# A change to a kernel

A Trainium2 kernel in raw Bass. Each change is traced through the code before it is run; then its result is given, and at the end why.

## The inputs

From the reference program:

~~~python
D_MODEL = 2048
BATCH = 1
SEQ = 256
DEPTH = 2
HEAD_DIM = 64
A_Q_HEADS = D_MODEL // (2 * HEAD_DIM)
A_KV_HEADS = 2
A_WINDOW = 128
B_HEADS = D_MODEL // (2 * HEAD_DIM)
C_HEADS = D_MODEL // HEAD_DIM
C_PAIRS = ((128, 1), (512, 4), (2048, 16))
BLOCK = 128
D_FF = ((8 * D_MODEL // 3 + 255) // 256) * 256
N_EVEN = (DEPTH + 1) // 2
N_ODD = DEPTH // 2
EVEN_IN = (A_Q_HEADS + 2 * A_KV_HEADS + 3 * B_HEADS) * HEAD_DIM
EVEN_OUT = (A_Q_HEADS + B_HEADS) * HEAD_DIM
ODD_IN = 3 * C_HEADS * HEAD_DIM
ODD_OUT = C_HEADS * HEAD_DIM
RMS_EPS = 1e-6
kernel_name = 'hybrid_swa_sink_stickbreak_dilated'
_drawn_inputs = setup_inputs
def setup_inputs(seed: int = 0) -> dict:
    key = jax.random.key(seed)
    ks = jax.random.split(key, 15)
    def normal(k, shape, scale):
        return jax.random.normal(k, shape, jnp.float32) * scale
    out_scale = (2.0 * DEPTH) ** -0.5
    return {
        'x': normal(ks[0], (BATCH, SEQ, D_MODEL), 1.0),
        'attn_norm': 1.0 + normal(ks[1], (DEPTH, D_MODEL), 0.1),
        'ffn_norm': 1.0 + normal(ks[2], (DEPTH, D_MODEL), 0.1),
        'even_w_in': normal(ks[3], (N_EVEN, D_MODEL, EVEN_IN), D_MODEL ** -0.5),
        'even_q_norm': 1.0 + normal(ks[4], (N_EVEN, HEAD_DIM), 0.1),
        'even_k_norm': 1.0 + normal(ks[5], (N_EVEN, HEAD_DIM), 0.1),
        'even_sinks': normal(ks[6], (N_EVEN, A_Q_HEADS), 0.5),
        'even_w_out': normal(ks[7], (N_EVEN, EVEN_OUT, D_MODEL), EVEN_OUT ** -0.5 * out_scale),
        'odd_w_in': normal(ks[8], (N_ODD, D_MODEL, ODD_IN), D_MODEL ** -0.5),
        'odd_q_norm': 1.0 + normal(ks[9], (N_ODD, HEAD_DIM), 0.1),
        'odd_k_norm': 1.0 + normal(ks[10], (N_ODD, HEAD_DIM), 0.1),
        'odd_w_out': normal(ks[11], (N_ODD, ODD_OUT, D_MODEL), ODD_OUT ** -0.5 * out_scale),
        'ffn_w_gate': normal(ks[12], (DEPTH, D_MODEL, D_FF), D_MODEL ** -0.5),
        'ffn_w_up': normal(ks[13], (DEPTH, D_MODEL, D_FF), D_MODEL ** -0.5),
        'ffn_w_down': normal(ks[14], (DEPTH, D_FF, D_MODEL), D_FF ** -0.5 * out_scale),
    }
def setup_inputs(seed=0):
    import zlib
    import numpy as np
    out = dict(_drawn_inputs(seed))
    spreads = {}
    factors = {'even_q_norm': 6.21,
     'even_k_norm': 5.646,
     'even_sinks': 23.683,
     'odd_q_norm': 4.162,
     'odd_k_norm': 4.096}
    for name, (base, spread) in spreads.items():
        noise = np.random.default_rng([zlib.crc32(name.encode()), seed]).standard_normal(out[name].shape)
        drawn = base * np.exp(spread * noise) if base else spread * noise
        out[name] = __import__('jax').numpy.asarray(drawn.astype(out[name].dtype))
    for name, factor in factors.items():
        out[name] = (out[name] * factor).astype(out[name].dtype)
    return out
~~~

## The kernel

This version passes the check below. Parts that the changes do not touch are left out, as marked.

~~~python
from contextlib import ExitStack, contextmanager
import numpy as np
import concourse.bass as bass
from concourse import mybir
F32 = mybir.dt.float32
F32R = mybir.dt.float32r
ALU = mybir.AluOpType
ACT = mybir.ActivationFunctionType
AX_X = mybir.AxisListType.X
P = 128
HD = 64
GROUP = 8
NB = 512
# ... lines 14 to 20 left out
PLAIN_Q, PLAIN_K = -1, -2
S384 = 3 * P
PAIRS = GROUP // 2
FOUR = (0, 1, 2, 3)
GROUPS_A = ((4, 7, 10, 13, 16, 19, 22, 25, 28, 31, 34), (0, 1, 2, 3, None, 4, 5, 6, 7))
FIRST_B = ((38, 41, 44, 47, 50, 53), FOUR)
SLOTS24 = ((1, 5, 9, 13, 17, 21), FOUR)
class Count:
# ... lines 29 to 32 left out
    def value(self, more=0, unit=1):
        at = (self.c + more) * unit
        return at if self.i is None else self.i * (self.per * unit) + at
# ... lines 36 to 38 left out
    def turn(self, ring, more=0, plus=0, unit=1):
        at = ((self.c + more) // ring + plus) * unit
        return at if self.i is None else self.i * (self.per // ring * unit) + at
class Counts:
    def __init__(self):
        self.half = Count()
        self.chunk = Count()
        self.x = Count()
        self.xT = Count()
        self.rms = Count()
        self.norm = Count()
        self.qkT = Count()
        self.pair = Count()
        self.hT = Count()
        self.kt = Count()
        self.sets = [Count(), Count()]
    @contextmanager
    def loop(self, eng, rounds, sets=(0, 0), **per):
        known = {"half": self.half, "chunk": self.chunk, "norm": self.norm, "qkT": self.qkT, "pair": self.pair,
                 "hT": self.hT, "kt": self.kt}
        every = [(v, per.get(k, 0)) for k, v in known.items()] + list(zip(self.sets, sets))
        start = [v.c for v, _ in every]
        with eng.Fori(0, rounds) as i:
            for v, k in every:
                v.i, v.per = (i, k) if k else (None, 0)
            yield i
# ... lines 65 to 80 stand in the diff
    k = np.arange(P)[None, :]
    dist = np.concatenate([q - k, q + P - k, q - k], 1)
    in_a = (dist >= 0) & (dist < 128)
    count = (((dist >= 0) & (dist <= 128)).astype(int) + ((dist >= 0) & (dist % 4 == 0))
             + ((dist >= 0) & (dist % 16 == 0)))
    c_mask = np.where(count > 0, np.log(np.maximum(count, 1)), NEG)
    keep = np.concatenate([k > q, np.ones((P, P)), k > q], 1)
    parts = {
        "minus_dist": -np.maximum(dist, 0.0),
        "a_mask": np.where(in_a, 0.0, NEG),
        "b_keep": keep,
        "b_mask": np.where(keep > 0, 0.0, NEG),
        "ident": np.eye(P),
        "tri": np.where(q >= k, -1.0, 0.0),
        "ones": np.full((P, P), -1.0),
        "slopes": np.tile(np.concatenate([2.0 ** (-8.0 * np.arange(1, n_a + 1) / n_a),
                                          2.0 ** (-8.0 * np.arange(1, n_c + 1) / n_c)]), (P, 1)),
        "half": np.full((P, 16), -0.5),
    }
    return np.concatenate([v.astype(np.float32) for v in parts.values()], 1), \
        {n: v.shape[1] for n, v in parts.items()}, c_mask.astype(np.float32)
def decoder_kernel(nc, widths, x_in, attn_norm, ffn_norm, even_w_in, even_q_norm, even_k_norm, even_sinks,
                   even_w_out, odd_w_in, odd_q_norm, odd_k_norm, odd_w_out, w_gate, w_up, w_down,
                   consts, c_mask_in, out):
    _, SEQ, D = x_in.shape
    FF = w_gate.shape[2]
    MT = SEQ // P
# ... lines 108 to 111 left out
    NA = even_sinks.shape[1]
    NC = D // HD
    CG = NC // GROUP
    assert MT == 2 and KT == 16 and JB == 4 and NA == 2 * GROUP and FF % NB == 0
    AQ, AK = NA * HD, 2 * HD
    OFF, at = {}, 0
    for name, width in widths.items():
        OFF[name] = at
        at += width
    BIG = ("minus_dist", "a_mask", "b_keep", "b_mask", "tri", "ones")
    CONSTS = len(widths) - 1 - len(BIG) + 8 + 1
    HALVES = 4 + 8 * 8 + 2 * 4 * 8 + 3 * CG * 8 + 2 * (2 * FB * 8 + FK * 2)
    BQ = AQ + 2 * AK
    with ExitStack() as ctx:
        def sb(name, shape, dt, stack=ctx):
            return stack.enter_context(nc.sbuf_tensor(name, shape, dt))
        def sem(name):
            return ctx.enter_context(nc.semaphore(name))
# ... lines 130 to 144 left out
        q_nat = sb("q_nat", [P, MT, NB], F32)
        k_nat = sb("k_nat", [P, MT, NB], F32)
        v_nat = sb("v_nat", [P, MT, NB], F32)
        qT = sb("qT", [P, 4, SEQ], F32)
        kT = sb("kT", [P, 4, SEQ], F32)
        sq = sb("sq", [P, MT, NB], F32)
        s_buf = sb("s_buf", [P, 2, S384], F32)
        p_buf = sb("p_buf", [P, 2, S384], F32)
# ... lines 153 to 157 left out
        sinks = sb("sinks", [P, NA], F32)
# ... lines 159 to 194 left out
        qkT_done = sem("qkT_done")
# ... lines 196 to 200 left out
        pt_ready = sem("pt_ready")
        log_ready = sem("log_ready")
        mid_ready = sem("mid_ready")
        o_done = sem("o_done")
        ohi_ready = sem("ohi_ready")
# ... lines 206 to 219 left out
        sp_made = sem("sp_made")
# ... lines 221 to 228 left out
        k_dup = k_nat[:, 0, :].rearrange("p (m n) -> p m n", m=MT)
        def score_banks(j, kind):
            b0 = 0 if kind == "soft" else 2 * (j % 2)
            return work_all[:, b0:b0 + 2, 0:S384]
        def out_banks(j, kind):
            b0 = 2 if kind == "soft" else 2 * (j % 2)
            return work_all[:, b0:b0 + 2, S384:NB]
        def both(t):
            return t.unsqueeze(1).broadcast_to([P, 2, S384])
        def taken_out(eng, n):
            for free, taken in zip(acc_free, n.sets):
                if taken.past(1):
                    eng.wait_ge(free, taken.value())
        def walk(eng, e):
            n = Counts()
            e.n = n
            norm_a = e.norm_a
            def half(**what):
                e.half(**what)
                n.half.c += 1
            def evacuate(dst, acc_set):
                e.evacuate(dst, acc_set)
                n.sets[acc_set].c += 1
            def xT(gain, j, needs=None, pair=None):
                e.xT(gain, j, needs, pair)
                n.xT.c += 1
            def norm_b(t):
                e.norm_b(t)
                n.norm.c += 1
            def qkT(src, dst, gain):
# ... lines 259 to 265 stand in the diff
            def block(acc_set, src=(xT_hi, xT_lo), extra=None, first=False, added=None):
                x0 = n.xT.c // JB * JB if n.xT.c % JB else n.xT.c - JB
                for k in range(8):
                    half(src=src, kts=(2 * k, 2 * k + 1), acc_set=acc_set, start=k == 0, stop=k == 7,
                         needs=(xT_ready, x0 + k // 2 + 1) if first else None, added=added)
                    if extra:
                        extra(k)
            def residual(banks):
                e.residual(banks)
                n.x.c += 1
            def down_residual(j, behind=0):
                e.down_residual(j, behind)
                n.x.c += 1
            def rms(step):
                if 0 <= step < JB:
                    e.squares(step)
                if step == JB:
                    e.rms()
                    n.rms.c += 1
            def out_projection(gain, kind, layer_c):
                src = (oT_hi, oT_lo)
                p0 = n.pair.c // (KT) * KT
                last = KT // 2 - 2
                k = 0
                for j in range(JB):
                    for cc in range(last):
                        half(src=src, kts=(2 * cc, 2 * cc + 1), acc_set=j % 2, start=cc == 0, stop=cc == last - 1,
                             needs=(oT_ready, p0 + 2 * cc + 2))
                        if k == 0 and kind == "stick":
                            qkT(q_nat, qT, PLAIN_Q)
                            qkT(k_nat, kT, PLAIN_K)
                        attend(SLOTS24, k, kind, 3 * 4, layer_c)
                        k += 1
                    e.partial(acc[2 * (j % 2):2 * (j % 2) + 2], j)
                    n.sets[j % 2].c += 1
# ... lines 301 to 308 left out
            def feed_forward(layer):
# ... lines 310 to 314 left out
                block(0, extra=with_gate, first=True, added=x0 - 1)
                e.gate(0)
                n.sets[0].c += 1
                block(1, added=x0)
                e.up(1)
                n.sets[1].c += 1
# ... lines 321 to 323 left out
                def ff_block(j, extra=None):
                    block(0, extra=lambda k: hidden(j) if k == 2 else None)
                    e.gate(0)
                    n.sets[0].c += 1
                    block(1, extra=extra)
                    e.up(1)
                    n.sets[1].c += 1
# ... lines 331 to 333 left out
                with n.loop(eng, FB - 2, half=16, sets=(1, 1), hT=1) as j:
                    ff_block(j)
                ff_block(FB - 2, lambda k: stage(0, 0) if k == 5 else None)
                def rows(at, tiles=4, start=False):
                    for t in range(tiles):
# ... lines 339 to 341 left out
                        stage(at + t + 1, (t + 1) % 4)
                        half(down=1, stage=t, start=start and t == 0)
                rows(0, start=True)
                with n.loop(eng, FK // 4 - 2, half=8, kt=4) as j:
# ... lines 346 to 374 left out
            def with_a_queries(k):
                rms(k + 1)
                if k == 3:
                    e.evacuate_kv(1)
                    n.sets[1].c += 1
                if k == 4:
                    norm_a(k_dup)
                if k == 6:
                    norm_b(k_dup)
            block(0, extra=with_a_queries)
            evacuate(q_nat, 0)
            def layer0(t):
                if t == 0:
                    norm_a(q_nat)
                if t == 2:
                    norm_b(q_nat)
                if t == 3:
                    qkT(k_dup, kT, 1)
                    qkT(q_nat, qT, 0)
                attend(GROUPS_A, t, "soft", 0, 0, 0)
                if t == 9:
                    norm_a(q_nat)
                if t == 11:
                    norm_b(q_nat)
                if t == 16:
                    qkT(q_nat, qT, 0)
                if t == 17:
                    evacuate(q_nat, 0)
                if t == 36:
                    evacuate(v_nat, 0)
                if t == 37:
                    qkT(q_nat, qT, PLAIN_Q)
                    qkT(k_nat, kT, PLAIN_K)
                attend(FIRST_B, t, "stick", 8)
            block(1, extra=layer0)
            evacuate(q_nat, 1)
            block(0, extra=lambda k: layer0(8 + k))
            block(1, extra=lambda k: layer0(16 + k))
            evacuate(k_nat, 1)
            block(0, extra=lambda k: layer0(24 + k))
            block(1, extra=lambda k: layer0(32 + k))
            evacuate(q_nat, 1)
            block(0, extra=lambda k: layer0(40 + k))
            evacuate(k_nat, 0)
            block(1, extra=lambda k: layer0(48 + k))
            evacuate(v_nat, 1)
            out_projection(2, "stick", None)
            feed_forward(0)
            x0 = n.x.c
            def with_queries(k):
                if k == 0:
                    down_residual(3, 1)
                if k == 1:
                    xT(1, 2, x0, pair=1)
                if k == 3:
                    xT(1, 3, x0 + 1, pair=0)
                rms(k - 2)
            block(0, extra=with_queries, first=True)
            evacuate(q_nat, 0)
            block(1, extra=lambda k: norm_a(q_nat) if k == 1 else norm_b(q_nat) if k == 3 else None)
            evacuate(k_nat, 1)
            block(0, extra=lambda k: norm_a(k_nat) if k == 1 else norm_b(k_nat) if k == 3 else None)
# ... lines 437 to 465 stand in the diff
            return None
        class Steps:
            def __init__(self, begin=nothing, first_split=nothing, half=nothing, evacuate=nothing,
                         evacuate_kv=nothing, xT=nothing, norm_a=nothing, norm_b=nothing, qkT=nothing,
                         attend=nothing, partial=nothing, residual=nothing, down_residual=nothing,
                         squares=nothing, rms=nothing, gate=nothing, up=nothing, hidden=nothing, stage=nothing):
                self.n, self.begin, self.first_split = None, begin, first_split
                self.half, self.evacuate, self.evacuate_kv, self.xT = half, evacuate, evacuate_kv, xT
                self.norm_a, self.norm_b, self.qkT, self.attend = norm_a, norm_b, qkT, attend
                self.partial, self.residual, self.down_residual = partial, residual, down_residual
                self.squares, self.rms = squares, rms
                self.gate, self.up, self.hidden, self.stage = gate, up, hidden, stage
        block = ctx.enter_context(nc.Block())
        @block.sync
        def _(sp):
            n = Counts()
            def chunk(src, tiles=None):
                if n.chunk.past(RAW):
                    sp.wait_ge(lo_ready, n.chunk.value(1 - RAW, unit=2))
                s = n.chunk.slot(RAW)
                dst = raw[:, s, :]
                if tiles:
# ... lines 488 to 498 left out
            def feed_forward(layer):
                with n.loop(sp, FB, chunk=8) as j:
                    columns(w_gate[layer], bass.ds(j * NB, NB))
                    columns(w_up[layer], bass.ds(j * NB, NB))
                with n.loop(sp, FK // 4 - 1, chunk=4) as j:
# ... lines 504 to 527 left out
            sp.wait_ge(s_ready, 2 * PAIRS)
            sp.dma_start(c["a_mask"][:, :], c_mask_in).then_inc(mask_loaded, 16)
            with n.loop(sp, CG, chunk=12) as g:
# ... lines 531 to 540 left out
        @block.gpsimd
        def _(pool):
            def begin():
# ... lines 544 to 551 left out
                pool.dma_start(sinks[:, :], even_sinks[0:1, :].broadcast_to([P, NA])).then_inc(const_loaded, 16)
                pool.wait_ge(const_loaded, 16 * CONSTS)
            def rms():
                pool.wait_ge(msq_ready, e.n.rms.value(1))
                pool.tensor_tensor(rstd[:, :], msq[:, :], c["half"][:, 0:MT], ALU.pow).then_inc(rstd_ready, 1)
            def norm_b(t):
                pool.wait_ge(hsum_ready, e.n.norm.value(1))
                w = GROUP if t is k_dup else MT * GROUP
                pool.tensor_tensor(hrstd[:, 0:w], hsum[:, 0:w], c["half"][:, 0:w], ALU.pow).then_inc(hrstd_ready, 1)
            e = Steps(begin=begin, rms=rms, norm_b=norm_b)
            walk(pool, e)
        @block.scalar
        def _(act):
            def split(more):
                n = e.n
                if n.half.i is None and n.half.c + more >= HALVES:
                    return
                s, r = n.half.slot(SPLIT, more), n.half.slot(2 * RAW, more)
                act.wait_ge(raw_loaded[r // 2], n.half.turn(2 * RAW, more, plus=1, unit=16))
                if n.half.i is not None or n.half.c + more >= SPLIT:
                    act.wait_ge(half_used, n.half.value(more + 1 - SPLIT))
                act.activation(w_hi[:, s, :], raw[:, r // 2, (r % 2) * HALF:(r % 2 + 1) * HALF],
                               ACT.Copy).then_inc(hi_ready, 1)
            def begin():
# ... lines 576 to 581 stand in the diff
            def evacuate(dst, acc_set):
                n = e.n
                act.wait_ge(half_used, n.half.value())
                act.wait_ge(rstd_ready, n.rms.value())
                if dst is v_nat:
                    act.wait_ge(o_done, n.pair.value())
                elif n.qkT.past(1):
                    act.wait_ge(qkT_done, n.qkT.value())
                for m in range(MT):
                    last = act.activation(dst[:, m, :], acc[2 * acc_set + m][:, :], ACT.Copy, scale=rstd[:, m:m + 1])
                last.then_inc(acc_free[acc_set], 1)
            def evacuate_kv(acc_set):
                act.wait_ge(half_used, e.n.half.value())
                act.wait_ge(rstd_ready, 1)
                for m in range(MT):
                    for g in range(2):
                        for r in range(2):
                            act.activation(k_dup[:, m, (2 * g + r) * HD:(2 * g + r + 1) * HD],
                                           acc[2 * acc_set + m][:, g * HD:(g + 1) * HD], ACT.Copy,
                                           scale=rstd[:, m:m + 1])
                    last = act.activation(v_nat[:, m, 0:AK], acc[2 * acc_set + m][:, AK:2 * AK], ACT.Copy,
                                          scale=rstd[:, m:m + 1])
                last.then_inc(acc_free[acc_set], 1)
            def xT_high(gain, j, needs, pair):
                act.wait_ge(xT_done, e.n.xT.value(1))
                for t in range(4):
                    kt = 4 * j + t
                    last = act.activation(xT_hi[:, kt, :],
                                          xT_banks(j, pair)[t // 2][:, (t % 2) * SEQ:(t % 2 + 1) * SEQ],
                                          ACT.Copy, scale=gains[:, gain * KT + kt:gain * KT + kt + 1])
                last.then_inc(xhi_ready, 1)
            def squares(j):
# ... lines 614 to 616 left out
                else:
                    act.wait_ge(x_ready, n.x.c - JB + j + 1)
                if n.rms.c or j:
                    act.wait_ge(sumsq_ready, n.rms.c * JB + j)
                for m in range(MT):
                    waste = (t_buf, p_buf)[m][:, :, :].rearrange("p a b -> p (a b)")[:, 0:NB]
                    last = act.activation(waste, x[:, m, j * NB:(j + 1) * NB], ACT.Square,
                                          accum_out=sumsq[:, m, j:j + 1])
                last.then_inc(sumsq_ready, 1)
            def qkT(src, dst, gain):
                act.wait_ge(qkT_done, e.n.qkT.value(1))
                if e.n.qkT.c == 0 and e.n.qkT.i is None:
                    act.wait_ge(qgain_made, 1)
                banks = work[2:4] if dst is kT else work[0:2]
                if src is k_dup:
                    banks = banks[0:1]
                scale = {PLAIN_Q: HD ** -0.5, PLAIN_K: 1.0}[gain] if gain < 0 else qk_gain[:, gain:gain + 1]
                for b, bank in enumerate(banks):
                    last = act.activation(dst[:, 2 * b:2 * b + 2, :].rearrange("p a b -> p (a b)"), bank[:, :],
                                          ACT.Copy, scale=scale)
                last.then_inc(qkT_ready, 1)
            def attend(what, j, gone, kind, kt0, slope, kv):
# ... lines 639 to 648 stand in the diff
                    act.wait_ge(mid_done, pair)
                    if before is not None:
                        act.wait_ge(o_done, before)
# ... lines 652 to 659 stand in the diff
                        act.wait_ge(mid_done, before)
                    for b in range(2):
                        for m, (lo, hi) in enumerate(((0, P), (P, S384))):
                            last = act.activation(p_buf[:, b, lo:hi], s_buf[:, b, lo:hi], ACT.Exp,
                                                  bias=nmax[:, b, m:m + 1], accum_out=den[:, b, m:m + 1])
                        if kv is not None:
                            at = slope + 2 * j + b
                            last = act.activation(sink_e[:, b, :], nmax[:, b, :], ACT.Exp, bias=sinks[:, at:at + 1])
# ... lines 668 to 674 stand in the diff
                    act.activation(s_buf[:, :, :], s_buf[:, :, :], ACT.Exp, scale=-1.0).then_inc(exp_ready, 1)
                    act.wait_ge(exp_ready, k)
                    act.activation(s_buf[:, :, :], s_buf[:, :, :], ACT.Ln, bias=1.0).then_inc(log_ready, 1)
            def gate(acc_set):
                n = e.n
                act.wait_ge(half_used, n.half.value())
                act.wait_ge(rstd_ready, n.rms.value())
                if n.sets[1].past(1):
                    act.wait_ge(acc_free[1], n.sets[1].value())
                for m in range(MT):
                    last = act.activation(silu_g[:, m, :], acc[2 * acc_set + m][:, :], ACT.Silu,
                                          scale=rstd[:, m:m + 1])
                last.then_inc(acc_free[acc_set], 1)
            def hidden(j):
                act.wait_ge(hT_done, e.n.hT.value(1))
                for b in range(2):
                    last = act.activation(hT[:, bass.ds(j * 4 + 2 * b, 2), :].rearrange("p a b -> p (a b)"),
                                          work[2 + b][:, :], ACT.Copy)
                last.then_inc(hT_ready, 1)
            def stage(kt, t):
                n = e.n
                act.wait_ge(hT_ready, n.hT.value())
# ... lines 697 to 700 left out
            e = Steps(begin=begin, first_split=split, half=lambda **w: split(AHEAD), evacuate=evacuate,
                      evacuate_kv=evacuate_kv, xT=xT_high, squares=squares, qkT=qkT, attend=attend,
                      gate=gate, hidden=hidden, stage=stage)
            walk(act, e)
        @block.vector
        def _(dve):
# ... lines 707 to 734 left out
                dve.wait_ge(sumsq_ready, k * JB)
                dve.tensor_reduce(msq[:, :], sumsq[:, :, :], AX_X, ALU.add).then_inc(sum_made, 1)
                dve.wait_ge(sum_made, k)
                dve.tensor_scalar(msq[:, :], msq[:, :], 1.0 / D, EPS, ALU.mult, ALU.add).then_inc(msq_ready, 1)
            def norm_a(t):
                k = e.n.norm.value(1)
                v = heads_view(t)
                w = v.shape[1]
                sqv = sq[:, :, :].rearrange("p m n -> p (m n)")[:, 0:w * HD].rearrange("p (h d) -> p h d", d=HD)
                taken_out(dve, e.n)
                dve.tensor_tensor(sqv, v, v, ALU.mult).then_inc(sq_made, 1)
                dve.wait_ge(sq_made, k)
                dve.tensor_reduce(hsum[:, 0:w], sqv, AX_X, ALU.add).then_inc(hsum_made, 1)
                dve.wait_ge(hsum_made, k)
                dve.tensor_scalar(hsum[:, 0:w], hsum[:, 0:w], 1.0 / HD, EPS, ALU.mult, ALU.add).then_inc(hsum_ready, 1)
            def norm_b(t):
                v = heads_view(t)
                w = v.shape[1]
                dve.wait_ge(hrstd_ready, e.n.norm.value(1))
                dve.tensor_tensor(v, v, hrstd[:, 0:w].unsqueeze(2).broadcast_to([P, w, HD]),
                                  ALU.mult).then_inc(normed, 1)
            def attend(what, j, gone, kind, kt0, slope, kv):
# ... lines 757 to 763 stand in the diff
                    dve.tensor_tensor(oT_lo[:, at, :].rearrange(halves, m=MT), out_banks(j, kind),
                                      oT_hi[:, at, :].rearrange(halves, m=MT).bitcast(F32),
# ... lines 766 to 772 stand in the diff
                        dve.wait_ge(big_loaded, 16 * len(BIG))
                    dve.wait_ge(s_done, pair)
                    for b in range(2):
                        at = bass.ds(slope + 2 * j + b, 1)
                        last = dve.scalar_tensor_tensor(out=s_buf[:, b, :], in0=c["minus_dist"][:, :],
                                                        scalar=c["slopes"][:, at], in1=work[b][:, 0:S384],
                                                        op0=ALU.mult, op1=ALU.add)
                    last.then_inc(dist_added, 1)
                    if kv is None:
                        dve.wait_ge(mask_loaded, 16)
                    dve.wait_ge(dist_added, soft)
                    dve.nop(nofuse=True)
                    for b in range(2):
                        for m, (lo, hi) in enumerate(((0, P), (P, S384))):
                            last = dve.tensor_tensor_reduce(s_buf[:, b, lo:hi], s_buf[:, b, lo:hi],
                                                            c["a_mask"][:, lo:hi], 1.0, -3e38, ALU.add, ALU.max,
                                                            smax[:, b, m:m + 1])
                    last.then_inc(max_made, 1)
                    dve.wait_ge(max_made, soft)
                    if kv is None:
                        last = dve.tensor_scalar(nmax[:, :, :], smax[:, :, :], -1.0, None, ALU.mult)
                    else:
                        for b in range(2):
                            at = slope + 2 * j + b
                            last = dve.tensor_scalar(nmax[:, b, :], smax[:, b, :], sinks[:, at:at + 1], -1.0,
                                                     ALU.max, ALU.mult)
                    last.then_inc(s_ready, 1)
                if (what, kind) == ("scale", "soft"):
                    dve.wait_ge(p_made, soft)
                    if kv is not None:
                        dve.tensor_tensor(den[:, :, :], den[:, :, :], sink_e[:, :, :], ALU.add).then_inc(den_made, 1)
                        dve.wait_ge(den_made, pair)
                    dve.reciprocal(rden[:, :, :], den[:, :, :]).then_inc(rden_made, 1)
                    dve.wait_ge(rden_made, soft)
                    for b in range(2):
                        for m, (lo, hi) in enumerate(((0, P), (P, S384))):
# ... lines 809 to 817 stand in the diff
                    dve.tensor_tensor(t_buf[:, :, :], t_buf[:, :, :], both(c["b_keep"][:, :]),
                                      ALU.mult).then_inc(mid_ready, 1)
            def partial(banks, j):
                n = e.n
                dve.wait_ge(half_used, n.half.value())
                dve.wait_ge(sumsq_ready, n.rms.value(unit=JB))
                for m in range(MT):
                    xs = x[:, m, j * NB:(j + 1) * NB]
                    last = dve.tensor_tensor(xs, banks[m][:, :], xs, ALU.add)
                last.then_inc(acc_free[j % 2], 1)
            def residual(banks):
                n = e.n
                j = n.x.c % JB
                dve.wait_ge(half_used, n.half.value())
                for s in range(2):
                    dve.wait_ge(acc_free[s], n.sets[s].value())
                for m in range(MT):
                    xs = x[:, m, j * NB:(j + 1) * NB]
                    last = dve.tensor_tensor(xs, banks[m][:, :], xs, ALU.add)
                last.then_inc(x_ready, 1)
            def down_residual(j, behind):
                n = e.n
                final = n.x.c >= 3 * JB
                halves = n.x.c // (2 * JB) * 2 + j // 2
                dve.wait_ge(sumsq_ready, n.rms.value(unit=JB))
                for m in range(MT):
                    at = MT * (j % 2) + m
                    if at < 2 * MT - 1:
                        dve.wait_ge(sums_done, halves * (2 * MT - 1) + at + 1)
# ... lines 847 to 854 left out
            def up(acc_set):
                n = e.n
                dve.wait_ge(half_used, n.half.value())
                dve.wait_ge(acc_free[0], n.sets[0].value())
# ... lines 859 to 869 left out
            e = Steps(first_split=first_split, half=lambda **w: split(AHEAD - 1), evacuate_kv=evacuate_kv, xT=xT_low,
                      rms=rms, norm_a=norm_a, norm_b=norm_b, attend=attend, partial=partial,
                      residual=residual, down_residual=down_residual, up=up, stage=stage)
            walk(dve, e)
        @block.tensor
        def _(pe):
            def begin():
                pe.wait_ge(gain_loaded, 16 * 3)
                pe.transpose(work[3][:, 0:4 * KT], s_buf[0:4 * KT, 0, 0:P],
# ... lines 879 to 883 left out
            def half(src=None, kts=None, acc_set=None, start=False, stop=False, width=NB, needs=None,
# ... lines 885 to 888 left out
                if down is None:
                    if start and n.sets[acc_set].past(1):
                        pe.wait_ge(acc_free[acc_set], n.sets[acc_set].value())
# ... lines 892 to 901 left out
                else:
                    if down == 0:
                        pe.wait_ge(slo_ready, n.kt.value(-staged_since))
                    if start:
                        pe.wait_ge(acc_free[down], n.sets[down].value())
# ... lines 907 to 917 left out
            def four_by_two(src, banks, tiles=4):
                for t in range(tiles):
                    for m in range(MT):
                        at = (t % 2) * SEQ + m * P
                        last = pe.transpose(banks[t // 2][:, at:at + P], src(m, t), ident[:, :])
# ... lines 923 to 935 left out
            def qkT(src, dst, gain):
# ... lines 937 to 939 left out
                else:
                    pe.wait_ge(normed, n.norm.value())
# ... lines 942 to 946 left out
            def hidden(j):
                n = e.n
                pe.wait_ge(acc_free[1], n.sets[1].value())
# ... lines 950 to 952 left out
            def attend(what, j, gone, kind, kt0, slope, kv):
# ... lines 954 to 956 left out
                if what == "pv":
                    pe.wait_ge(pt_ready, pair)
                    if n.pair.past(1) or j:
                        pe.wait_ge(oT_ready, n.pair.value(j))
                    pt, o = t_buf if kind == "soft" else p_buf, out_banks(j, kind)
                    for k, m, first, stop in ((0, 1, True, False), (0, 0, True, True), (1, 1, False, True)):
                        for b in range(2):
                            h = 2 * (j % 4) + b if kv is None else j // 4
                            last = pe.matmul(o[rows[b], m, :], v_nat[:, k, h * HD:(h + 1) * HD],
                                             pt[:, b, (k + m) * P:(k + m + 1) * P], start=first, stop=stop)
                    last.then_inc(o_done, 1)
                if (what, kind) == ("mid", "soft"):
                    pe.wait_ge(mid_ready, pair)
                    if n.pair.past(1) or j:
                        pe.wait_ge(pt_ready, n.pair.value(j))
                    if n.pair.past(1) or gone:
                        pe.wait_ge(oT_ready, n.pair.value(gone))
                    for b in range(2):
                        for k in range(3):
                            last = pe.transpose(work[2 + b][:, k * P:(k + 1) * P], p_buf[:, b, k * P:(k + 1) * P],
                                                ident[:, :])
                    last.then_inc(mid_done, 1)
                if (what, kind) == ("mid", "stick"):
                    pe.wait_ge(mid_ready, pair)
                    pe.wait_ge(oT_ready, n.pair.value(gone))
                    banks = score_banks(j, kind)
                    for b in range(2):
                        pe.matmul(banks[:, b, :], c["tri"][:, :], t_buf[:, b, :], start=False, stop=False,
                                  skip_group_check=True)
                        last = pe.matmul(banks[:, b, P:SEQ], c["ones"][:, :], t_buf[:, b, SEQ:S384], start=False,
                                         stop=True, skip_group_check=True)
                    last.then_inc(mid_done, 1)
                if what == "qk" and j == 0:
                    pe.wait_ge(qkT_ready, n.qkT.value())
                    taken_out(pe, n)
                if (what, kind) == ("qk", "soft"):
                    key = j if kv is None else j // 4
                    for m, (lo, hi) in ((1, (P, S384)), (0, (0, P))):
                        for b in range(2):
                            last = pe.matmul(work[b][:, lo:hi], qT[rows[b], j % 4, m * P:(m + 1) * P],
                                             kT[rows[b], key, 0:hi - lo], start=True, stop=True)
                    last.then_inc(s_done, 1)
                if (what, kind) == ("qk", "stick"):
                    banks = score_banks(j, kind)
                    for b in range(2):
                        pe.matmul(banks[:, b, 0:SEQ], kT[rows[b], j, 0:P], qT[rows[b], j, :], start=True, stop=False,
                                  skip_group_check=True)
                    for b in range(2):
                        last = pe.matmul(banks[:, b, SEQ:S384], kT[rows[b], j, P:SEQ], qT[rows[b], j, P:SEQ],
                                         start=False, stop=False, skip_group_check=True)
                    last.then_inc(s_done, 1)
            e = Steps(begin=begin, half=half, xT=xT, qkT=qkT, hidden=hidden, attend=attend)
            walk(pe, e)
_INS = ['x', 'attn_norm', 'ffn_norm', 'even_w_in', 'even_q_norm', 'even_k_norm', 'even_sinks', 'even_w_out',
        'odd_w_in', 'odd_q_norm', 'odd_k_norm', 'odd_w_out', 'ffn_w_gate', 'ffn_w_up', 'ffn_w_down']
def kernel(**inputs):
    import numpy as _np
    import concourse.bacc as _bacc
# ... lines 1015 to 1019 left out
    for name, a in [(name, inputs[name]) for name in _INS] + [('consts', consts), ('c_mask', c_mask)]:
        a = _np.ascontiguousarray(a)
        arrays[f"in_{name}_dram"] = a
        args.append(nc.dram_tensor(f"in_{name}_dram", a.shape, _mybir.dt.from_np(a.dtype), kind="ExternalInput").ap())
    args.append(nc.dram_tensor("out_0_dram", inputs['x'].shape, _mybir.dt.float32, kind="ExternalOutput").ap())
# ... lines 1025 to 1027 left out
~~~

## The check

Each version is built for the chip and then run in the instruction-level simulator with its race detector on. The run must end, and the outputs must be finite and agree with the reference within bounds. A version can fail by a data race, a semaphore race, a deadlock, NaN or inf, wrong values, a read of memory that it has not written, or a refusal by the build. The simulator fills memory that was never written with NaN and refuses most reads of bytes that still belong to an earlier tile.

## Change 1, to the kernel above

~~~diff
--- before.py
+++ after.py
@@ -65,16 +65,17 @@
             for (v, k), c in zip(every, start):
                 assert v.c == c + k, (v.c, c, k)
                 v.i, v.c, v.per = None, c + rounds * k, 0
-def steps_at(slots, k):
+def steps_at(slots, k, kind):
     at, pairs = slots
     out = []
     for i, t in enumerate(at):
         qk, mid, pv = (pairs[v] if 0 <= v < len(pairs) else None for v in (i, i - 1, i - 2))
         gone = sum(v is not None for v in pairs[:max(i - 2, 0)])
         if t == k:
-            out += [("mid", mid, gone), ("pv", pv, gone), ("qk", qk, gone)]
+            last = [("qk", qk, gone), ("hi", pv, gone)]
+            out += [("mid", mid, gone), ("pv", pv, gone)] + (last if kind == "stick" else last[::-1])
         if t + 1 == k:
-            out += [("scale", qk, gone), ("evac", pv, gone)]
+            out += [("scale", qk, gone), ("lo", pv, gone)]
     return [step for step in out if step[1] is not None]
 def make_constants(n_a, n_c):
     q = np.arange(P)[:, None]
@@ -259,7 +260,7 @@
                 e.qkT(src, dst, gain)
                 n.qkT.c += 1
             def attend(slots, k, kind, kt0, layer_c=None, kv=None):
-                for what, j, gone in steps_at(slots, k):
+                for what, j, gone in steps_at(slots, k, kind):
                     e.attend(what, j, gone, kind, kt0, layer_c, kv)
                 if k == slots[0][-1] + 1:
                     n.pair.c += sum(v is not None for v in slots[1])
@@ -437,29 +438,25 @@
             evacuate(v_nat, 0)
             qkT(q_nat, qT, 2)
             qkT(k_nat, kT, 3)
-            with n.loop(eng, CG - 1, half=24, norm=2, qkT=2, pair=PAIRS, sets=(2, 1)) as g:
+            def group(g, b):
                 slope0 = g * GROUP + NA
-                block(0, extra=lambda k: attend(SLOTS24, k, "soft", g * 4, slope0))
-                evacuate(q_nat, 0)
-                def c2(k):
-                    attend(SLOTS24, k + 8, "soft", g * 4, slope0)
-                    if k == 1:
-                        norm_a(q_nat)
-                    if k == 3:
-                        norm_b(q_nat)
-                block(1, extra=c2)
-                evacuate(k_nat, 1)
-                def c3(k):
-                    attend(SLOTS24, k + 16, "soft", g * 4, slope0)
-                    if k == 1:
-                        norm_a(k_nat)
-                    if k == 3:
-                        norm_b(k_nat)
-                    if k == 5:
+                def at(t):
+                    attend(SLOTS24, t, "soft", g * 4, slope0)
+                    if t in (11, 19):
+                        norm_a(q_nat if t == 11 else k_nat)
+                    if t in (14, 22):
+                        norm_b(q_nat if t == 14 else k_nat)
+                    if t == 21:
                         qkT(q_nat, qT, 2)
-                block(0, extra=c3)
-                evacuate(v_nat, 0)
+                block(b, extra=at)
+                evacuate(q_nat, b)
+                block(1 - b, extra=lambda k: at(8 + k))
+                evacuate(k_nat, 1 - b)
+                block(b, extra=lambda k: at(16 + k))
+                evacuate(v_nat, b)
                 qkT(k_nat, kT, 3)
+            for g in range(CG - 1):
+                group(g, (g + 1) % 2)
             out_projection(3, "soft", NA + (CG - 1) * GROUP)
             feed_forward(1)
         def nothing(*args, **named):
@@ -576,6 +573,7 @@
                 for r, g in ((0, attn_norm), (2 * KT, ffn_norm)):
                     act.dma_start(s_buf[r:r + 2 * KT, 0, 0:P],
                                   g.rearrange("l (t p) -> (l t) p", p=P)).then_inc(gain_loaded, 16)
+                act.preload_act_table_set("natural_log_exp_and_others")
                 act.wait_ge(gainT_done, 1)
                 act.activation(gains[:, :], work[3][:, 0:4 * KT], ACT.Copy).then_inc(gains_ready, 1)
                 act.wait_ge(gains_ready, 1)
@@ -639,10 +637,8 @@
                 n = e.n
                 pair = n.pair.value(j + 1)
                 before = n.pair.value(j) if n.pair.past(1) or j else None
-                if what == "evac":
+                if what == "hi":
                     act.wait_ge(o_done, pair)
-                    if kind == "stick" and j + 2 < PAIRS:
-                        act.wait_ge(sp_made, pair + 2 - NA // 2)
                     dst = oT_hi[:, bass.ds(kt0 + j, 1), :].rearrange("p a (m q) -> p (a m) q", m=MT)
                     act.activation(dst, out_banks(j, kind), ACT.Copy).then_inc(ohi_ready, 1)
                 if (what, kind) == ("mid", "soft"):
@@ -652,8 +648,7 @@
                     act.activation(t_buf[:, :, :], work_all[:, 2:4, 0:S384], ACT.Copy).then_inc(pt_ready, 1)
                 if (what, kind) == ("mid", "stick"):
                     act.wait_ge(s_ready, pair)
-                    act.wait_ge(o_done, before)
-                    act.activation(p_buf[:, :, :], s_buf[:, :, :], ACT.Exp).then_inc(pt_ready, 1)
+                    act.activation(p_buf[:, :, :], p_buf[:, :, :], ACT.Exp).then_inc(pt_ready, 1)
                 if (what, kind) == ("qk", "soft"):
                     act.wait_ge(s_ready, pair)
                     if before is not None:
@@ -668,7 +663,7 @@
                     last.then_inc(p_made, 1)
                 if (what, kind) == ("qk", "stick"):
                     act.wait_ge(s_done, pair)
-                    act.wait_ge(pt_ready, before)
+                    act.wait_ge(mid_ready, before)
                     k = pair - NA // 2
                     act.activation(s_buf[:, :, :], score_banks(j, kind), ACT.Abs).then_inc(abs_ready, 1)
                     act.wait_ge(abs_ready, k)
@@ -757,7 +752,7 @@
                 n = e.n
                 pair = n.pair.value(j + 1)
                 soft = pair if kv is not None else pair - NA // 2
-                if what == "evac":
+                if what == "lo":
                     dve.wait_ge(ohi_ready, pair)
                     at = bass.ds(kt0 + j, 1)
                     halves = "p a (m q) -> p (a m) q"
@@ -766,7 +761,8 @@
                                       ALU.subtract).then_inc(oT_ready, 1)
                 if (what, kind) == ("mid", "stick"):
                     dve.wait_ge(mid_done, pair)
-                    dve.tensor_tensor(s_buf[:, :, :], score_banks(j, kind), both(c["b_mask"][:, :]),
+                    dve.wait_ge(o_done, n.pair.value(j))
+                    dve.tensor_tensor(p_buf[:, :, :], score_banks(j, kind), both(c["b_mask"][:, :]),
                                       ALU.add).then_inc(s_ready, 1)
                 if (what, kind) == ("qk", "soft"):
                     if kv == 0 and j == 0:
@@ -809,9 +805,11 @@
                             last = dve.tensor_scalar(p_buf[:, b, lo:hi], p_buf[:, b, lo:hi], rden[:, b, m:m + 1],
                                                      None, ALU.mult)
                     last.then_inc(mid_ready, 1)
-                if (what, kind) == ("qk", "stick"):
+                if (what, kind) == ("scale", "stick"):
                     stick = pair - NA // 2
                     dve.wait_ge(log_ready, stick)
+                    if j >= 2:
+                        dve.wait_ge(ohi_ready, n.pair.value(j - 1))
                     dve.scalar_tensor_tensor(out=t_buf[:, :, :], in0=score_banks(j, kind), scalar=0.0,
                                              in1=s_buf[:, :, :], op0=ALU.max, op1=ALU.add).then_inc(sp_made, 1)
                     dve.wait_ge(sp_made, stick)
~~~

### Trace

1. Hunks in order.
 - `steps_at` gains `kind`. Evacuation splits into `hi` (slot t) and `lo` (slot t+1). Stick puts `hi` after `qk`, soft puts it before.
 - The walk passes `kind`.
 - The layer 1 group loop changes from `n.loop` to Python. Accumulator sets alternate through `b`, and the norms move to t = 11, 14, 19, 22.
 - ACT gains `preload_act_table_set`.
 - ACT `hi` drops its `sp_made` wait.
 - ACT stick `mid` works in place on `p_buf` and drops its `o_done` wait.
 - ACT stick `qk` waits `mid_ready` instead of `pt_ready`.
 - DVE `evac` becomes `lo`.
 - DVE stick `mid` writes `p_buf` after a new `o_done` wait.
 - DVE stick softplus moves to `scale` (t+1) with a new `ohi_ready` wait.

2. Stick schedule by hand, FIRST_B, slots 38, 41, 44, 47, 50, 53, pair base 8.
 - t=38: qk0. t=39: scale0.
 - t=41: mid0, qk1. t=42: scale1.
 - t=44: mid1, pv0, qk2, hi0. t=45: scale2, lo0.
 - t=47: mid2, pv1, qk3, hi1. t=48: scale3, lo1.
 - t=50: mid3, pv2, hi2. t=51: lo2.
 - t=53: pv3, hi3. t=54: lo3, and the pair count becomes 12.
 Each stick pair has one each of mid_ready, s_ready, pt_ready, ohi_ready and oT_ready, so the per-pair counts still line up with the soft ones.

3. Is `s_buf` safe when ACT writes Abs for pair j? Its only stick reader on another engine is now DVE's `scalar_tensor_tensor`. `act.wait_ge(mid_ready, before)` needs the previous pair's keep-multiply, which follows `dve.wait_ge(sp_made, stick)`. For j=0, before=8 means the last soft scale, which waits `p_made`, so ACT's own soft Exp has read `s_buf`. In the out projection before=12 covers pair 11. Ordered.

4. Is `p_buf` safe? DVE `mid` writes it after `dve.wait_ge(o_done, n.pair.value(j))`, that is, after PV of pair j-1, its previous reader. At j=0 the value is 8, and mid_done of stick pair 0 on PE comes after the soft transposes of `p_buf`. ACT's in-place Exp waits `s_ready` for this pair, and PE `pv` waits `pt_ready`. The ACT wait that was removed is carried by s_ready, since DVE waited on o_done before incrementing it.

5. Is `t_buf` safe? Scale(j) writes at t+1. DVE's `mid`(j-1) at slot t waited `mid_done` for j-1, which is PE's read. At j=0, log_ready depends on s_done, which PE issues after its last PV over `t_buf`; the Trainium skill's tensor page states that matmuls complete in program order. Closed.

6. PSUM banks, stick: pair j uses banks 2*(j%2) and the next one for both scores and output. Take slot 44. PE writes mid1 (banks 2,3), pv0 (0,1), qk2 (0,1).
 - ACT hi0 reads 0,1. Could it meet qk2's write? ACT's order is mid1, qk2, hi0, and qk2 begins with `act.wait_ge(s_done, pair)`, so PE has finished.
 - Could hi0 meet DVE scale2, which reads banks 0,1? The PSUM page counts read against read as a collision. `if j >= 2: dve.wait_ge(ohi_ready, n.pair.value(j - 1))` gives 8+1=9, which is hi0. Exact.
 - scale2 against ACT Abs2: `log_ready` orders them.
 - DVE mid1 reads 2,3 while ACT touches 0,1. It cannot meet PE pv1, which needs `pt_ready` for pair 1.
 - lo0 at 45 reads 0,1. PE mid2 at 47 waits `oT_ready` at gone=1, value 9. That holds it back.
 For j=0,1 no earlier ACT `hi` of this run uses those banks. At slots 50 and 53 there is no qk: hi2 reads 0,1 while mid3 is in 2,3; hi3 waits o_done 12, after mid3's banks were read.

7. Does the stick order form a cycle? At slot 44, ACT mid1 waits s_ready(1), which waits DVE mid1, which waits mid_done(1) and o_done(0). PE mid1 needs mid_ready(1), from scale1 at 42. PE pv0 needs pt_ready(0), from ACT at 41. DVE scale2 waits log_ready(2) and ohi_ready(0), both issued by ACT at 44, behind nothing that DVE does at 45. Slot 53: pv3 needs pt_ready(3) from 50 and oT_ready through pair 2 from 51. No cycle. The weight splits sit at `half`, before `attend` of the same step, so PE does not starve behind them.

8. Soft `hi` moved earlier. ACT at slot i: mid(i-1) waits mid_done and o_done(i-2), and hi(i-2) waits that same o_done. Banks 2,3 are next written by PE mid(i), held by `oT_ready` at gone and by `pt_ready`. DVE lo waits `ohi_ready`. For the None at index 4 of GROUPS_A: at slot 19 hi3 waits pv3, which needs pt_ready(3) from 16 and lo2 from 17; at slot 22, mid of pair 4 has gone=4, and lo3 came at 20. No hang.

9. Unrolled groups, CG=4, so g=0,1,2 with b=1,0,1. The sets run 1,0,1 / 0,1,0 / 1,0,1, after a set 0 block and before set 0 of the out projection. `evacuate(q_nat, b)` and the others pass the set that the block used, and `n.sets` moves with it. The totals change from (6,3) to (4,5). Later waits use `n.sets[..].value()`, so in the printed lines they follow the totals. Each group still has 24 halves, 4 pairs, 2 norms and 2 qkT, matching SP's 12 chunks. SP keeps its dynamic loop, but only its values matter to the others.

10. Norm timing. q_nat is evacuated after t=7, squared at 11, scaled at 14. k_nat is evacuated after t=15, squared at 19, scaled at 22. `qkT(q_nat, qT, 2)` at 21 waits `normed` at a count including q (14), not k (22); k follows at the end. `hsum` for k is written after DVE's norm_b(q) waited `hrstd_ready`. The last qk of the group is at 13, so replacing qT at 21 follows its reads on PE. `evacuate(v_nat, b)` runs after t=23, with the pair count raised at 22, so its o_done wait covers pv3. Some PE `qkT` waits are omitted, but their position relative to pair counts is unchanged.

11. Operands. The DVE add takes one PSUM tensor and one SBUF mask, into SBUF. Softplus has PSUM in0 and SBUF in1. Integer slope and kt0 values already occur in `out_projection`. `group` takes g and b as arguments, so no late binding occurs.

12. `act.preload_act_table_set("natural_log_exp_and_others")`: the set name appears in the ScalarE page with both exp and ln. It has no tensor operand. The Trainium skill does not describe the method, so its acceptance is not proved; Silu needs a load elsewhere, which the back end places according to that page.

13. Weighing: no race, wrong count or cycle was found. The riskiest new access is DVE's softplus read of the bank that ACT `hi` reads, closed by the `ohi_ready` wait at `n.pair.value(j - 1)`. Next is the `p_buf` overwrite, closed by DVE's `o_done` wait. What remains is mainly the preload call and the omitted lines. The forecast is a pass.

Verdict before the run: it passes the check (chance of passing: 88 in 100).

### Result

The version failed with a data race.

~~~text
RaceCondition: Single-core race (core 0)
READ(qT) without proper synchronization with prior op WRITE(qT) which is Activation instruction #108, but this READ is only synchronized with Activation instructions through #107.
Prior Instruction I-840 : ACT Activation wait:S[qkT_done]>=3 out=[dt.float32@qT_set:[[1024, 128], [1, 512]]] in=[dt.float32@work_set:[[2048, 128], [1, 512]], 0, dt.float32@qk_gain_set:[[4, 128], [1, 1]], 0] func=ActivationFunctionType.Copy 
Current Instruction I-5373 :  PE Matmult out=[dt.float32@work_set+128:[[2048, 128], [1, 256]]] in=[dt.float32@kT_set+256:[[1024, 64], [1, 256]], dt.float32@qT_set+128:[[1024, 64], [1, 128]]] start_tensor_calc=True stop_tensor_calc=True tile_size=(64, 128) tile_position=(0, 0) 
~~~

## Trying a fix

The message sets the first `qT` write of the third `qkT` (`qkT_done` >= 3, t=16, Activation #108) against PE's read at `kT`+256, `qT`+128: key 1, m=1, so soft pair 4, t=19. PE waits for `qkT_ready` only at `j == 0`. Before `qk`(4), `pv`(3) waits `oT_ready` 3. Its evacuation on ACT used to run at t=17, after the `qkT`, and so carried the order. Now `steps_at` emits `("hi", pv, gone)` at t=16, before that `qkT`: ACT runs mid(3), hi(2) as #107, then #108. `oT_ready` 3 therefore covers only #107. The repair must order PE's `qk`(4) after the third `qkT`'s copy on ACT, and a wait for the third `qkT_ready` does that. A wait there keeps the early `hi`. The other printed `qkT` calls precede a `j == 0` score, which already waits.

~~~diff
--- before.py
+++ after.py
@@ -985,6 +985,7 @@
                                          stop=True, skip_group_check=True)
                     last.then_inc(mid_done, 1)
+                if what == "qk" and j in (0, GROUP // 2):
+                    pe.wait_ge(qkT_ready, n.qkT.value())
                 if what == "qk" and j == 0:
-                    pe.wait_ge(qkT_ready, n.qkT.value())
                     taken_out(pe, n)
                 if (what, kind) == ("qk", "soft"):
~~~

At t=19 `n.qkT.value()` is 3: two calls at t=3, one at t=16. ACT increments `qkT_ready` on the second activation, so both `qT` halves and the reads of `work[0:2]` are complete. The needed transposes precede the wait on PE, so no cycle arises. Index 4 occurs only in `GROUPS_A`. The next increment needs a later PE `qkT`, so the count is safe. The remaining risk is another order formerly carried by the late evacuation, in left-out lines. Chance of passing: 84 in 100.

The patched version passed the check.

The run confirms that the wait closes the reported read and that the check finds nothing else; the patched version was not run on a chip. The patch cures the fault. It keeps the early `hi` and every other part of the change, repeats no `taken_out`, and holds PE only until a copy that its matmul needs. No other printed place needs mending. The preload call, the unrolled groups and the stick reordering passed together, and none is proven alone.

## Why change 1 failed

The rule comes from the code's issue order: of ACT's own work, a semaphore orders only what ACT issued up to and including the step that raises it. Before the change that step was the evacuation one slot after the `qT` copy, and it protected the score of pair 4 by accident. A chip has no order there either: PE could read stale `qT`, and its matmul could write `work` banks that ACT still reads, which the Trainium skill's PSUM page calls a collision.

The trace in hindsight. Step 8 fell short, though what it says about banks and hangs holds. It wrote "Soft `hi` moved earlier" and tested the gap in `GROUPS_A` at slots 19 and 22 for banks and for a hang only. The gap leaves room for `qkT(q_nat, qT, 0)` at t=16, and the step never asked how PE learns that the new `qT` is written.

Step 10 asked about `qT` only for layer 1, where each group begins at j=0 and the wait stands. Slot 19 of layer 0 was left assumed. Step 13 is where the false conclusion stands: it ranked the softplus read as the riskiest access, left mainly the preload call and the omitted lines as a risk, and forecast a pass, while the uncovered access was PE's read of `qT` in printed lines.

The printed code showed the gap: the guard is `j == 0`, the call order puts `attend` before `qkT`, and the old `if t + 1 == k` put the evacuation one step later. A list of ACT's increments after the copy that PE waits on by t=19, directly or through DVE, would have come out empty for the changed version. The stick steps' counts and step 9's set totals of 4 and 5 recount correctly.

To carry over. When a change moves a step that increments a semaphore earlier on its queue, list what it moved past, and for each write or read passed that another engine depends on look for a wait there, direct or through a third engine, that still covers it, above all where the direct wait is guarded by a condition such as `j == 0`.
